# A change to a kernel

A Trainium2 kernel in Tile. Each change is traced through the code before it is run; then its result is given, and at the end why.

## The inputs

From the reference program:

~~~python
D_MODEL = 2048
BATCH = 1
SEQ = 256
DEPTH = 2
CHUNK = 64
RWKV_WIDTH = D_MODEL // 2
RWKV_HEAD = 64
RWKV_HEADS = RWKV_WIDTH // RWKV_HEAD
CONV_WIDTH = D_MODEL - RWKV_WIDTH
SHORT_CONV = 3
DECAY_LORA = 64
AAA_LORA = 64
MV_LORA = 32
GATE_LORA = 160
RWKV_COLS = 3 * RWKV_WIDTH + DECAY_LORA + AAA_LORA + GATE_LORA
EVEN_COLS = RWKV_COLS + 3 * CONV_WIDTH
GN_EPS = 64e-5
FOX_HEADS = 16
FOX_HEAD = D_MODEL // FOX_HEADS
Q_BLOCK = 128
ODD_COLS = 3 * D_MODEL + FOX_HEADS
D_FF = 5632
FFN_CONV = 3
LN_EPS = 1e-5
N_EVEN = (DEPTH + 1) // 2
N_ODD = DEPTH // 2
DN_ALPHA = (2 * DEPTH) ** 0.25
DN_BETA = (8 * DEPTH) ** -0.25
kernel_name = 'hybrid_rwkv7_shortconv_fox_convffn_deepnorm'
_drawn_inputs = setup_inputs
def setup_inputs(seed: int = 0) -> dict:
    key = jax.random.key(seed)
    ks = jax.random.split(key, 32)
    f32 = jnp.float32
    nrm = lambda k, shape, s: jax.random.normal(k, shape, f32) * s
    D, RW, CW = D_MODEL, RWKV_WIDTH, CONV_WIDTH
    ratio = jnp.linspace(0.0, 1.0, RW, dtype=f32)
    return {
        'x': nrm(ks[0], (BATCH, SEQ, D), 1.0),
        'ln_g': 1.0 + nrm(ks[1], (DEPTH, 2, D), 0.02),
        'ln_b': nrm(ks[2], (DEPTH, 2, D), 0.02),
        'ev_w_in': nrm(ks[3], (N_EVEN, D, EVEN_COLS), D ** -0.5),
        'ev_mu': jax.random.uniform(ks[4], (N_EVEN, RWKV_COLS), f32),
        'ev_w0': -6.5 + 5.0 * ratio ** 0.85 + nrm(ks[5], (N_EVEN, RW), 0.1),
        'ev_w2': nrm(ks[6], (N_EVEN, DECAY_LORA, RW), 0.1 * DECAY_LORA ** -0.5),
        'ev_a0': nrm(ks[7], (N_EVEN, RW), 0.1),
        'ev_a2': nrm(ks[8], (N_EVEN, AAA_LORA, RW), 0.5 * AAA_LORA ** -0.5),
        'ev_g2': nrm(ks[9], (N_EVEN, GATE_LORA, RW), GATE_LORA ** -0.5),
        'ev_k_k': 0.85 + nrm(ks[10], (N_EVEN, RW), 0.05),
        'ev_k_a': 1.0 + nrm(ks[11], (N_EVEN, RW), 0.05),
        'ev_r_k': -0.04 + nrm(ks[12], (N_EVEN, RWKV_HEADS, RWKV_HEAD), 0.05),
        'ev_lnx_g': 1.0 + nrm(ks[13], (N_EVEN, RW), 0.02),
        'ev_lnx_b': nrm(ks[14], (N_EVEN, RW), 0.02),
        'ev_v0': 1.0 + nrm(ks[15], (N_EVEN - 1, RW), 0.1),
        'ev_v1': nrm(ks[16], (N_EVEN - 1, RW, MV_LORA), RW ** -0.5),
        'ev_v2': nrm(ks[17], (N_EVEN - 1, MV_LORA, RW), MV_LORA ** -0.5),
        'ev_conv_w': nrm(ks[18], (N_EVEN, SHORT_CONV, CW), SHORT_CONV ** -0.5),
        'ev_w_out': nrm(ks[19], (N_EVEN, D, D), DN_BETA * D ** -0.5),
        'od_w_in': nrm(ks[20], (N_ODD, D, ODD_COLS), D ** -0.5),
        'od_b_f': jnp.linspace(1.0, 6.0, FOX_HEADS, dtype=f32) + nrm(ks[21], (N_ODD, FOX_HEADS), 0.1),
        'od_w_out': nrm(ks[22], (N_ODD, D, D), DN_BETA * D ** -0.5),
        'ff_w_up': nrm(ks[23], (DEPTH, D, 2 * D_FF), D ** -0.5),
        'ff_conv_w': nrm(ks[24], (DEPTH, FFN_CONV, 2 * D_FF), FFN_CONV ** -0.5),
        'ff_conv_b': nrm(ks[25], (DEPTH, 2 * D_FF), 0.02),
        'ff_w_down': nrm(ks[26], (DEPTH, D_FF, D), DN_BETA * D_FF ** -0.5),
    }
def setup_inputs(seed=0):
    import zlib
    import numpy as np
    out = dict(_drawn_inputs(seed))
    spreads = {}
    factors = {'ev_w2': 8.0,
     'ev_a0': 8.0,
     'ev_k_k': 8.0,
     'ev_k_a': 7.64,
     'ev_r_k': 3.786,
     'ev_lnx_g': 28.12,
     'ev_lnx_b': 28.443,
     'ff_conv_b': 6.597}
    for name, (base, spread) in spreads.items():
        noise = np.random.default_rng([zlib.crc32(name.encode()), seed]).standard_normal(out[name].shape)
        drawn = base * np.exp(spread * noise) if base else spread * noise
        out[name] = __import__('jax').numpy.asarray(drawn.astype(out[name].dtype))
    for name, factor in factors.items():
        out[name] = (out[name] * factor).astype(out[name].dtype)
    return out
~~~

## The kernel

This version passes the check below. Parts that the changes do not touch are left out, as marked.

~~~python
import math
from contextlib import ExitStack
import numpy as np
import concourse.bass as bass
from concourse import mybir
F32 = mybir.dt.float32
F32R = mybir.dt.float32r
AF = mybir.ActivationFunctionType
ALU = mybir.AluOpType
PSUM = bass.MemoryType.PSUM
P = 128
T = 256
HD = 64
CH = 64
NCK = T // CH
BASE = 16
FH = 128
LN_EPS = 1e-5
GN_EPS = 64e-5
ALPHA = 4 ** 0.25
NEG = -1e30
C_DEC = math.exp(-0.5)
PIECE = 4
CHUNK = 8
NUT, NY, NZ, ND, NRAW, NNI = 1, 2, 1, 1, 4, 3
AHEAD = 3
STEPS = 3
ROWS = 4
WAIT = (2, 4, 6, 22, 4)
FOXW = (4, 2, 2, 15)
ORDER = "rrc"
def even_order(nr, nc):
    n = dict(r=0, c=0)
    o = []
    while n["r"] < nr:
        k = ORDER[len(o) % len(ORDER)]
        o.append((k, n[k]))
        n[k] += 1
    return o + [("c", q) for q in range(n["c"], nc)]
def _cols(w, sel, pad=0):
    a = w[:, sel]
    if pad:
        a = np.concatenate([a, np.zeros((w.shape[0], pad), w.dtype)], axis=1)
    return a
def _wtiles(blocks):
    out = []
    for b in blocks:
        k = b.shape[0] // P
        out.append(b.reshape(k, P, P).transpose(1, 0, 2).reshape(P, k * P))
    return np.ascontiguousarray(np.stack(out))
def _vec(v):
    return v.reshape(-1, P).T
def _constants():
    c = {}
    c["ident"] = np.eye(P, dtype=np.float32)
    blk = np.zeros((P, P), np.float32)
    blk[:64, :64] = 1.0
    blk[64:, 64:] = 1.0
    c["blk"] = blk
    s = np.arange(P)[:, None] % CH
    t = np.arange(CH)[None, :]
# ... lines 62 to 64 left out
    c["eye"] = (s == t).astype(np.float32)
    c["off"] = (s // BASE > t // BASE).astype(np.float32)
    c["scan"] = np.tile((np.arange(T) % CH != 0).astype(np.float32), (P, 1))
    q = np.arange(P)[:, None]
# ... lines 69 to 71 left out
def _pack(d):
    offs, parts, o = {}, [], 0
    for n, a in d.items():
        a = np.ascontiguousarray(a)
        assert a.shape[0] == P
        offs[n] = (o, a.shape[1])
        o += a.shape[1]
        parts.append(a)
    return np.ascontiguousarray(np.concatenate(parts, axis=1)), offs
def layout(i):
    i = {n: np.asarray(a) for n, a in i.items()}
    D = i["x"].shape[2]
    KT = D // P
    RW = i["ev_w0"].shape[1]
    NR = RW // P
    CW = i["ev_conv_w"].shape[2]
    NCV = CW // P
    F = i["ff_w_down"].shape[1]
    NF = F // P
    H = i["od_b_f"].shape[1]
    cfg = dict(D=D, KT=KT, NR=NR, NCV=NCV, NF=NF, H=H)
    arr = {}
    arr["xt"] = np.ascontiguousarray(i["x"][0].T.reshape(KT, P, T).transpose(1, 0, 2).reshape(P, KT * T))
# ... lines 95 to 97 left out
    RC = R0 + 288
    bl = [w[:, R0:R0 + 128], w[:, R0 + 128:R0 + 256], np.tile(w[:, R0 + 256:RC], (1, 4))]
    mub = [mu[R0:R0 + 128], mu[R0 + 128:R0 + 256], np.tile(mu[R0 + 256:RC], 4)]
# ... lines 101 to 130 left out
    arr["g2b"] = np.tile(g2[P:], (4, 1))
# ... lines 132 to 146 left out
    arr["prm"], poff = _pack(prm)
    con = _constants()
    con["one"] = np.ones((P, 1), np.float32)
    con["lneps"] = np.full((P, 1), LN_EPS, np.float32)
    con["gneps"] = np.full((P, 1), GN_EPS, np.float32)
    keep = ("ident", "one", "lneps", "gneps")
    arr["con"], coff = _pack({n: con[n] for n in keep})
    arr["cone"], cfg["eoff"] = _pack({n: v for n, v in con.items() if n not in keep and n != "caus"})
    arr["caus"] = con["caus"]
    cfg["poff"] = poff
    cfg["coff"] = coff
    return arr, cfg
class Trunk:
    def __init__(self, tc, ctx, cfg, a, out):
# ... lines 161 to 163 left out
        self.mp = ctx.enter_context(tc.tile_pool(name="main", bufs=1))
        self.wp = ctx.enter_context(tc.tile_pool(name="wgt", bufs=1))
        self.tp = ctx.enter_context(tc.tile_pool(name="tmp", bufs=1))
        self.pg = ctx.enter_context(tc.tile_pool(name="pg", bufs=4, space=PSUM))
        self.pm = ctx.enter_context(tc.tile_pool(name="pm", bufs=4, space=PSUM))
# ... lines 169 to 172 left out
    def nm(self, s):
        self.uid += 1
        return f"{s}_{self.uid}"
    def tmp(self, cols=T, dt=F32, tag="tmp", bufs=8):
        return self.tp.tile([P, cols], dt, tag=tag, name=self.nm(tag), bufs=bufs)
    def psm(self):
        return self.pm.tile([P, 512], F32, tag="m", name=self.nm("psm"))
    def act(self, out, in_, func, bias=0.0, scale=1.0, **kw):
        return self.nc.scalar.activation(out=out, in_=in_, func=func, bias=bias, scale=scale, **kw)
    def nle(self, out, in_, func, bias=0.0, scale=1.0, **kw):
        i = self.act(out, in_, func, bias, scale, **kw)
        self.behind(i, self.fence)
        return i
    def behind(self, i, j):
        self.tc.add_manual_dep(i.ins, j.ins.name, mybir.DependencyInfo(
            mybir.DependencyClass.NoSync, mybir.DependencyReason.DATA), reason="table")
    def set_fence(self, after):
        self.fence = self.nc.scalar.preload_act_table_set("natural_log_exp_and_others")
        self.behind(self.fence, after)
    def stt(self, out, in0, scalar, in1, op0, op1):
        return self.nc.vector.scalar_tensor_tensor(out=out, in0=in0, scalar=scalar, in1=in1, op0=op0, op1=op1)
    def tt(self, out, in0, in1, op, eng=None):
        return (eng or self.nc.vector).tensor_tensor(out=out, in0=in0, in1=in1, op=op)
    def split(self, dst, src):
        self.nc.scalar.copy(out=dst[:, 0:T], in_=src)
        self.tt(dst[:, T:2 * T], src, dst[:, 0:T].bitcast(F32), ALU.subtract)
    def load(self, src, cols, view=None):
        raw = self.wp.tile([P, CHUNK * P], F32, tag="raw", name=self.nm("raw"), bufs=NRAW)
        dst = raw[:, 0:cols]
        self.nc.sync.dma_start(out=dst if view is None else view(dst), in_=src)
        return raw
    def halves(self, raw, o, n):
        nc = self.nc
        wh = self.wp.tile([P, PIECE * P], F32R, tag="wh", name=self.nm("wh"), bufs=6)
        wl = self.wp.tile([P, PIECE * P], F32R, tag="wl", name=self.nm("wl"), bufs=6)
        src = raw[:, o * P:(o + n) * P]
        nc.scalar.copy(out=wh[:, 0:n * P], in_=src)
        self.tt(wl[:, 0:n * P], src, wh[:, 0:n * P].bitcast(F32), ALU.subtract)
        return wh, wl
    def mms(self, p, hl, n, k0, xs, K, parts=()):
        nc = self.nc
        def mm(out, lhsT, rhs, start=False, stop=False):
            return nc.tensor.matmul(out, lhsT=lhsT, rhs=rhs, start=start, stop=stop)
        for k in range(n):
            x = xs[k0 + k]
            if k0 + k in parts:
                c = slice(k * P, (k + 1) * P)
                for q, (wh, wl) in zip(p, hl):
                    mm(q[:, 0:T], wh[:, c], x[:, 0:T], start=k0 + k == 0)
                    mm(q[:, T:2 * T], wl[:, c], x[:, 0:T])
                for q, (wh, wl) in zip(p, hl):
                    mm(q[:, T:2 * T], wh[:, c], x[:, T:2 * T])
                continue
            for q, (wh, wl) in zip(p, hl):
                c = slice(k * P, (k + 1) * P)
                i = nc.tensor.matmul(q, lhsT=wh[:, c], rhs=x[:, 0:2 * T], start=(k0 + k == 0), stop=False)
                if self.pending:
                    self.behind(i, self.lastsm)
                self.pending = False
                self.lastmm = nc.tensor.matmul(q[:, T:2 * T], lhsT=wl[:, c], rhs=x[:, 0:T], start=False, stop=(k0 + k == K - 1))
    def pump(self):
        self.now += 1
        n = 0
        for g in list(self.gens):
            if g[1] <= self.now:
                self.step(g)
                n += 1
                if n == STEPS:
                    break
    def step(self, g):
        self.lead = True
        try:
            g[1] = self.now + (next(g[0]) or 1)
        except StopIteration:
            self.gens.remove(g)
    def small(self, i):
        if self.lead:
            self.behind(i, self.lastmm)
            if self.lastsm is not None:
                self.behind(i, self.lastsm)
        self.lead = False
        self.lastsm = i
        self.pending = True
        return i
    def bank(self):
        return self.pg.tile([P, 2 * T], F32, tag="g", name=self.nm("psg"))
    def chunk(self, ps, w, j, k0, xs, one=False):
        K = len(xs)
        nk = min(CHUNK, K - k0)
        raw = self.load(w[j, :, k0 * P:(k0 + nk) * P], nk * P)
        for o in range(0, nk, PIECE):
# ... lines 264 to 270 left out
            for k in range(n):
                x, c = xs[k0 + o + k], slice(k * P, (k + 1) * P)
                for q, (m, h) in enumerate(((0, 0), (0, 1), (1, 0))):
                    self.nc.tensor.matmul(ps[:, 0:T], lhsT=hl[m][:, c], rhs=x[:, h * T:(h + 1) * T],
                                          start=k0 + o + k + q == 0, stop=k0 + o + k == K - 1 and q == 2)
    def gemm(self, w, j, xs, one=False):
        ps = self.bank()
        for k0 in range(0, len(xs), CHUNK):
            self.chunk(ps, w, j, k0, xs, one)
        return ps
    def gemm2(self, w, xs):
        ps = [self.bank(), self.bank()]
        ks = list(range(0, len(xs), CHUNK))
        for j in range(2):
            for k0 in ks[:-1]:
                self.chunk(ps[j], w, j, k0, xs)
        while self.gens:
            self.pump()
        for j in range(2):
            self.chunk(ps[j], w, j, ks[-1], xs)
        return ps
# ... lines 292 to 308 left out
        mm = self.nc.tensor.matmul
        def piece(k0):
            n = min(4, self.KT - k0)
            hl = []
            for j in (0, 2):
                raw = self.load(w[j:j + 2, :, k0 * P:(k0 + n) * P].rearrange("j p c -> p j c"), 2 * n * P,
                                lambda d: d.rearrange("p (j c) -> p j c", j=2))
                hl += [self.halves(raw, 0, n), self.halves(raw, n, n)]
            return n, hl
# ... lines 318 to 330 left out
    def evac_late(self, ps, out, scale):
        uv = self.tmp(2, tag="uv", bufs=4)
        self.nc.scalar.copy(out=uv, in_=ps[:, T:T + 2])
        self.tt(uv, uv, ps[:, T + 2:T + 4], ALU.add)
        t = self.tmp(tag="ev", bufs=2)
        self.stt(t, self.mean, uv[:, 0:1], ps[:, 0:T], ALU.mult, ALU.subtract)
        self.stt(t, t, -1.0, self.rstd, ALU.mult, ALU.mult)
        if scale is None:
            self.act(out, t, AF.Identity, bias=uv[:, 1:2])
        else:
            self.nc.vector.tensor_scalar(out=out, in0=t, scalar1=uv[:, 1:2], scalar2=scale, op0=ALU.add, op1=ALU.mult)
    def evac(self, ps, out, scale=None):
        if isinstance(ps, tuple):
            return self.evac_late(ps[0], out, scale)
        t = self.tmp(tag="ev", bufs=2)
        if scale is None:
            self.nc.scalar.copy(out=t, in_=ps[:, T:2 * T])
            self.tt(out, ps[:, 0:T], t, ALU.add)
        else:
            self.act(t, ps[:, T:2 * T], AF.Identity, scale=scale)
            self.stt(out, ps[:, 0:T], scale, t, ALU.mult, ALU.add)
    def proj_ln(self, w, xs, l, s, x, wn=None):
        with self.tc.tile_pool(name="z", bufs=1, reuse_waits="tile") as zp:
            return self._proj_ln(zp, w, xs, l, s, x, wn)
    def _proj_ln(self, zp, w, xs, l, s, x, wn):
        nc, KT = self.nc, self.KT
        NS = min(4, KT - 2)
        S = zp.tile([P, 2 * T], F32, tag="lnS", name=self.nm("lnS"), bufs=1)
        shift = None
        z, xp = [], []
        done = 0
        g, b = self.prm(f"lg{l}{s}"), self.prm(f"lb{l}{s}")
        if wn is not None:
            gb = zp.tile([P, KT, 4], F32R, tag="gb", name=self.nm("gb"), bufs=1)
# ... lines 365 to 386 left out
        for j in range(KT):
            zj = zp.tile([P, T], F32, tag="z", name=self.nm("z"), bufs=KT)
# ... lines 389 to 398 left out
            if j == NS:
                pt = self.psm()
                nc.tensor.matmul(pt[:, 0:T], lhsT=self.ones_s, rhs=S[:, 0:T], start=True, stop=True)
                shift = zp.tile([P, T], F32, tag="shift", name=self.nm("shift"), bufs=1)
# ... lines 403 to 419 left out
        def rest():
# ... lines 421 to 429 left out
            self.mean = self.mp.tile([P, T], F32, tag="mean", name=self.nm("mean"), bufs=1)
# ... lines 431 to 433 left out
            self.rstd = self.mp.tile([P, T], F32, tag="rstd", name=self.nm("rstd"), bufs=1)
            self.nle(var, var, AF.Ln, bias=self.con("lneps"))
            self.nle(self.rstd, var, AF.Exp, scale=-0.5)
        def apply(k, eng):
            c = slice(k, k + 1)
            t = z[k]
# ... lines 440 to 459 left out
        def hook(k0, n):
            if k0 == 0:
                rest()
            for k in range(k0, k0 + n):
                apply(k, nc.gpsimd)
        first = self.gemm4_late(wn, xp, hook)
        return nx, first
    def xtile(self):
        return self.mp.tile([P, 2 * T + 6], F32R, tag="x", name=self.nm("x"), bufs=self.KT)
    def con(self, n):
        if n in self.cfg["coff"]:
            o, c = self.cfg["coff"][n]
            return self.cn[:, o:o + c]
        o, c = self.cfg["eoff"][n]
        return self.cne[:, o:o + c]
    def prm(self, n):
        o, c = self.cfg["poff"][n]
        return self.pr[:, o:o + c]
    def start(self):
        nc = self.nc
        self.fence = nc.scalar.preload_act_table_set("exp_and_others")
        self.ones = self.mp.tile([P, P], F32, tag="ones", name="ones")
        nc.gpsimd.memset(self.ones, 1.0 / self.cfg["D"])
        self.ones_s = self.mp.tile([P, P], F32, tag="ones_s", name="ones_s")
        nc.gpsimd.memset(self.ones_s, 1.0 / (P * min(4, self.KT - 2)))
        self.pad = []
        for q in range(4):
            t = self.tmp(T + 2, tag=f"pad{q}", bufs=1)
            nc.gpsimd.memset(t[:, 0:2], 0.0)
            self.pad.append(t)
    def constants(self):
        nc, a = self.nc, self.a
        self.pr = self.mp.tile([P, a["prm"].shape[1]], F32, tag="prm", name="prm")
        nc.sync.dma_start(out=self.pr, in_=a["prm"])
        self.cn = self.mp.tile([P, a["con"].shape[1]], F32, tag="con", name="con")
        nc.sync.dma_start(out=self.cn, in_=a["con"])
    def even(self):
        tc, cfg, a = self.tc, self.cfg, self.a
        NR, NCV = cfg["NR"], cfg["NCV"]
        with tc.tile_pool(name="evm", bufs=1, reuse_waits="tile") as mpool:
            x, M = self.even_in(mpool)
            return self.proj_ln(a["w_evo"], M, 0, 0, x, a["w_up0"])
    def even_in(self, mpool):
        tc, nc, cfg, a = self.tc, self.nc, self.cfg, self.a
        NR, NCV, KT = cfg["NR"], cfg["NCV"], self.KT
        w = a["w_ev"]
        with ExitStack() as ctx:
            ep = ctx.enter_context(tc.tile_pool(name="even", bufs=1, reuse_waits="tile"))
            dp = ctx.enter_context(tc.tile_pool(name="evd", bufs=1, space=bass.MemoryType.DRAM))
            def et(shape, tag, bufs=1, dt=F32):
                return ep.tile([P] + shape, dt, tag=tag, name=self.nm(tag), bufs=bufs)
            def mt(dt):
                return mpool.tile([P, 2 * T], dt, tag="M", name=self.nm("M"), bufs=NR + NCV)
            self.et, self.dp = et, dp
            x = []
            def loadx(k0, n):
                raw = self.load(a["xt"][:, k0 * T:(k0 + n) * T], n * T)
                for k in range(n):
                    xt = self.xtile()
                    self.split(xt, raw[:, k * T:(k + 1) * T])
                    x.append(xt)
            first = self.gemm4(w, x, loadx)
            self.constants()
            def const(n):
                t = et([a[n].shape[1]], n)
                nc.sync.dma_start(out=t, in_=a[n])
                return t
            self.cne = const("cone")
            w2a2 = self.load(a["w2a2"], NR * P)
            nmu = et([3 + 3 * (NR + NCV)], "nmu")
            nc.gpsimd.tensor_scalar(out=nmu, in0=self.prm("mu"), scalar1=-1.0, scalar2=1.0, op0=ALU.mult, op1=ALU.add)
            half = {}
            for n, m, o in (("w0", 0.5, 0.0), ("a0", 0.5, 0.0), ("k_a", 0.5, 0.0), ("k_a", -0.5, 1.0)):
                q = n if o == 0.0 else "n" + n
                half[q] = et([NR], "h" + q)
                nc.gpsimd.tensor_scalar(out=half[q], in0=self.prm(n), scalar1=m, scalar2=o, op0=ALU.mult, op1=ALU.add)
            self.half = half
            self.inv = []
            zero = et([2 * CH], "zero")
            nc.gpsimd.memset(zero, 0.0)
            for q in range(2):
                Ld = dp.tile([NCK, P, CH], F32, tag=f"Ld{q}", name=f"Ld{q}")
                Ud = dp.tile([NCK, P, 2, CH], F32, tag=f"Ud{q}", name=f"Ud{q}")
                nc.gpsimd.dma_start(out=Ud.rearrange("c p q t -> p c (q t)"), in_=zero.unsqueeze(1).broadcast_to([P, NCK, 2 * CH]))
                self.inv.append((Ld, Ud))
            npad = [0]
            def padded(ps):
                t = self.pad[npad[0] % 4]
                npad[0] += 1
                self.evac(ps, t[:, 2:T + 2])
                return t
            mu = self.prm("mu")
            def shifted(ps, j, out):
                t = padded(ps)
                q = self.tmp()
                self.act(q, t[:, 2:T + 2], AF.Identity, scale=nmu[:, j:j + 1])
                return self.stt(out, t[:, 1:T + 1], mu[:, j:j + 1], q, ALU.mult, ALU.add)
            L = et([T], "bon", AHEAD)
            shifted(first[0], 0, L)
            self.act(L[0:64], L[0:64], AF.Tanh)
            G = self.tmp(), self.tmp()
            for g, ps, q in zip(G, first[1:3], (1, 2)):
                shifted(ps, q, g)
                self.act(g, g, AF.Tanh, scale=0.5)
                nc.gpsimd.tensor_scalar(out=g, in0=g, scalar1=0.5, scalar2=0.5, op0=ALU.mult, op1=ALU.add)
            Ga = et([2, NCK, CH], "UT", NUT).rearrange("p n c t -> p (n c t)").bitcast(F32R)
            self.split(Ga, G[0])
            Gb = et([NCK, CH], "Y", NY).rearrange("p c t -> p (c t)").bitcast(F32R)
            nc.scalar.copy(out=Gb, in_=G[1])
            for r in (slice(32, 64), slice(96, 128)):
                self.tt(Gb[r], G[1][r], Gb[r].bitcast(F32), ALU.subtract)
            lora, gates = [], []
            def loras():
                yield 2
                for p in range(NR):
                    t = mt(F32)
                    for q, n in enumerate(("w0", "a0")):
# ... lines 577 to 580 left out
                    lora.append(t)
                    if p < NR - 1:
                        yield
                self.set_fence(tanh)
                ga = self.load(a["g2a"], NR * P)
                gb = self.load(a["g2b"], NR * P)
                for o in range(0, NR, PIECE):
                    n = min(PIECE, NR - o)
                    gh, gl = self.halves(ga, o, n)
                    bh, bl = self.halves(gb, o, n)
                    nc.gpsimd.tensor_copy(out=bh[64:P, 0:n * P], in_=bl[64:P, 0:n * P].bitcast(F32))
                    yield 2
                    for p in range(n):
                        ps = self.psm()
# ... lines 595 to 597 left out
                        for q, (lhsT, rhs) in enumerate(k):
                            self.small(nc.tensor.matmul(ps[:, 0:T], lhsT=lhsT, rhs=rhs, start=q == 0, stop=q == len(k) - 1))
                        gate = et([T], "gate", NR)
                        nc.scalar.copy(out=gate, in_=ps[:, 0:T])
                        gates.append(gate)
                        yield
            self.gates = gates
            self.gens.append([loras(), 0])
            self.step(self.gens[0])
            M = [None] * (NR + NCV)
            def pair(p, j):
                rkv = []
                for q in range(3):
                    ps = first[3] if j + q == 3 else self.gemm(w, j + q, x)
                    t = et([T], f"rkv{q}", 2)
                    dve = shifted(ps, j + q, t)
                    rkv.append(t)
                return rkv, dve
            def conv(p, j):
                pb, pc, ph = [self.gemm(w, j + q, x) for q in range(3)]
                gb = self.tmp()
                self.evac(pb, gb)
                gc = self.tmp()
                self.evac(pc, gc)
                hh = self.tmp()
                self.evac(ph, hh)
                u = self.pad[npad[0] % 4]
                npad[0] += 1
                dve = self.tt(u[:, 2:T + 2], gc, hh, ALU.mult)
                c = self.tmp()
                self.act(c, u[:, 2:T + 2], AF.Identity, scale=self.prm("sc2")[:, p:p + 1])
                self.stt(c, u[:, 1:T + 1], self.prm("sc1")[:, p:p + 1], c, ALU.mult, ALU.add)
                self.stt(c, u[:, 0:T], self.prm("sc0")[:, p:p + 1], c, ALU.mult, ALU.add)
                self.tt(c, c, gb, ALU.mult)
                M[NR + p] = mt(F32R)
                self.split(M[NR + p], c)
                return dve
            def done(p):
                M[p] = mt(F32R)
                return M[p]
            for n, (kind, p) in enumerate(even_order(NR, NCV)):
                j = 3 + 3 * n
                if kind == "r":
                    rkv = pair(p, j)[0]
                    while len(lora) < NR:
                        self.pump()
                    self.gens.append([self.rwkv(p, rkv, lora[p], done), 0])
                else:
                    conv(p, j)
            while self.gens:
                self.pump()
            return x, M
    def rwkv(self, p, rkv, lora, done):
        nc, et = self.nc, self.et
        r, k, v = rkv
        pc = slice(p, p + 1)
        HV = (slice(0, 64), slice(64, 128))
        HS = tuple((n, h, HV[1 - n]) for n, h in enumerate(HV))
        def c3(t):
            return t.rearrange("p (c t) -> p c t", c=NCK)
        def mm(out, lhsT, rhs, start=True, stop=True):
            return self.small(nc.tensor.matmul(out, lhsT=lhsT, rhs=rhs, start=start, stop=stop))
        def tr(out, x, h, at=0):
            i = self.con("ident")[h, h]
            if at:
                return mm(out, x, i)
            return self.small(nc.tensor.transpose(out=out, in_=x, identity=i))
        sq = et([T], "etmp", 4)
        self.act(sq, k, AF.Square, scale=self.prm("k_k")[:, pc])
        tw, ta = lora[:, 0:T], lora[:, T:2 * T]
        sw = et([T], "sw")
        nc.vector.tensor_scalar(out=sw, in0=tw, scalar1=0.5, scalar2=0.5, op0=ALU.mult, op1=ALU.add)
        cs = et([T], "cs")
        nc.vector.tensor_tensor_scan(out=cs, data0=self.con("scan"), data1=sw, initial=0.0, op0=ALU.mult, op1=ALU.add)
        self.tt(sw, cs, sw, ALU.subtract, nc.gpsimd)
        einc = et([T], "einc")
        self.nle(einc, cs, AF.Exp, scale=-C_DEC)
        self.nle(sw, sw, AF.Exp, scale=-C_DEC)
        self.nle(cs, cs, AF.Exp, scale=C_DEC)
        eexc, einv = sw, cs
        f = et([T], "etmp", 4)
        self.act(f, ta, AF.Identity, bias=self.half["nk_a"][:, pc], scale=self.half["k_a"][:, pc])
        kf = et([T], "kf")
        self.tt(kf, k, f, ALU.mult, nc.gpsimd)
        yield WAIT[0]
        psn = self.psm()
        mm(psn[:, 0:T], self.con("blk"), sq)
        rn = et([T], "etmp", 4)
        nc.vector.tensor_scalar(out=rn, in0=psn[:, 0:T], scalar1=1e-24, scalar2=None, op0=ALU.max)
        self.nle(rn, rn, AF.Ln)
        self.nle(rn, rn, AF.Exp, scale=-0.5)
        kn = et([T], "etmp", 4)
        self.stt(kn, k, self.prm("k_k")[:, pc], rn, ALU.mult, ALU.mult)
        ar = et([NCK, 2, CH], "ar", AHEAD)
        bk = et([NCK, 2, CH], "bk")
        for n, h, o in HS:
            self.tt(ar[h, :, 1 - n, :], c3(r[h]), c3(einc[h]), ALU.mult)
            self.tt(bk[h, :, 1 - n, :], c3(kf[h]), c3(einv[h]), ALU.mult)
        for n, h, o in HS:
            self.stt(ar[h, :, n, :], c3(kn[h]), -1.0, c3(eexc[h]), ALU.mult, ALU.mult)
        self.stt(kn, ta, 1.0, kn, ALU.add, ALU.mult)
        for n, h, o in HS:
            self.stt(bk[h, :, n, :], c3(kn[h]), 0.5, c3(einv[h]), ALU.mult, ALU.mult)
        rk = et([T], "etmp", 4)
        self.stt(rk, r, self.prm("r_k")[:, pc], kf, ALU.mult, ALU.mult)
        pend = et([NCK], "pend", AHEAD)
        nc.scalar.copy(out=pend, in_=c3(einc)[:, :, CH - 1])
        yield WAIT[1]
        pm = [self.psm().rearrange("p (c f) -> p c f", c=NCK) for _ in HV]
        for c in range(NCK):
            for n, h, o in HS:
                mm(pm[n][:, c], bk[h, c], ar[h, c])
        eye = self.con("eye").unsqueeze(1).broadcast_to([P, NCK, CH])
        m = []
        ni = et([NCK, CH], "ni", NNI)
        for n, h, o in HS:
            t = et([NCK, 2, CH], f"m{n}", AHEAD)
            mask = self.con("mq")[:, n * 128:n * 128 + 128].unsqueeze(1).broadcast_to([P, NCK, 2 * CH])
            self.tt(t.rearrange("p c q t -> p c (q t)"), pm[n], mask, ALU.mult)
            self.tt(ni[h], t[h, :, n], eye[h], ALU.add, nc.gpsimd)
            nc.gpsimd.tensor_copy(out=t[h, :, n], in_=ar[h, :, n])
            m.append(t)
        Ld, Ud = self.inv[p % 2]
        DQ = nc.sync, nc.scalar
        NB = CH // BASE
        nb = 2 * NCK
        DQ[0].dma_start(out=Ld.rearrange("c p f -> p c f"), in_=ni)
        X = et([2, BASE, BASE], "D", ND)
        lv = Ld.rearrange("c (h b t) (e s) -> b e (c h) t s", h=2, b=NB, e=NB)
        for b in range(NB):
            DQ[0].dma_start(out=X[b * nb:(b + 1) * nb, 0], in_=lv[b, b])
        yield
        sv = et([2, NCK, CH], "sv", AHEAD)
        tok = et([2, NCK, CH], "tok", AHEAD)
        pt = [self.psm() for _ in HV]
        for c in range(NCK):
            cc = slice(c * CH, (c + 1) * CH)
            for n, h, o in HS:
                tr(pt[n][:, cc], bk[h, c].rearrange("p q t -> p (q t)"), h)
            for n, h, o in HS:
                tr(pt[n][o, T + c * CH:T + (c + 1) * CH], v[h, cc], h, o.start)
        for n, h, o in HS:
            nc.scalar.copy(out=tok[:, n].rearrange("p c t -> p (c t)"), in_=pt[n][:, 0:T])
            nc.scalar.copy(out=sv[o, n], in_=c3(pt[n][o, T:2 * T]))
        yield
        psb = self.psm()
        mm(psb[:, 0:T], self.con("blk"), rk)
        bon = et([T], "bon", AHEAD)
        self.tt(bon, psb[:, 0:T], v, ALU.mult)
        self.act(bon, bon, AF.Identity, bias=self.prm("lnx_b")[:, pc])
        yield WAIT[2]
        n = NB * nb
        A = X[0:n, 0]
        for i in range(1, BASE - 1):
            j = BASE - 1 - i
            pr = et([BASE * BASE // 4], "pr", 2)[0:n, 0:i * j].rearrange("p (a b) -> p a b", a=i)
            self.tt(pr, A[:, 0:i, i:i + 1].broadcast_to([n, i, j]), A[:, i:i + 1, i + 1:].broadcast_to([n, i, j]), ALU.mult)
            self.tt(A[:, 0:i, i + 1:], A[:, 0:i, i + 1:], pr, ALU.add)
            if i % ROWS == 0:
                yield
        nc.vector.tensor_copy(out=X[0:n, 1], in_=A.rearrange("p a b -> p b a"))
        uv = Ud.rearrange("c (h b r) q (e t) -> b e (c h) q r t", h=2, b=NB, e=NB)
        for b in range(NB):
            for q in range(2):
                DQ[q].dma_start(out=uv[b, b][:, q], in_=X[b * nb:(b + 1) * nb, q])
        UT = et([2, NCK, CH], "UT", NUT)
        DQ[0].dma_start(out=UT, in_=Ud.rearrange("c p q t -> p q c t"))
        yield WAIT[3]
        psz = self.psm()
        for c in range(NCK):
            for n, h, o in HS:
                mm(psz[h, c * CH:(c + 1) * CH], ni[h, c], UT[h, 1, c])
        Z = ni
        off = self.con("off").unsqueeze(1).broadcast_to([P, NCK, CH])
        self.tt(Z, c3(psz[:, 0:T]), off, ALU.mult)
        yield
        U = UT[:, 0]
        for q in range(NB - 1):
            psu = self.psm()
            for c in range(NCK):
                for n, h, o in HS:
                    mm(psu[h, c * CH:(c + 1) * CH], Z[h, c], U[h, c])
            U = et([NCK, CH], "Y", NY)
            self.tt(U, c3(psu[:, 0:T]), UT[:, 0], ALU.add)
            yield
        pr = self.psm()
        py = pr[:, T:2 * T]
        for c in range(NCK):
            cc = slice(c * CH, (c + 1) * CH)
            for n, h, o in HS:
                q = slice(0, P) if c else o
                mm(pr[h, cc], m[n][q, c, n], sv[q, n, c])
            if c:
                for n, h, o in HS:
                    mm(py[h, cc], ar[h, c, 1 - n], sv[h, n, c], stop=False)
            R = et([HD], "R", 3)
            nc.scalar.copy(out=R, in_=pr[:, cc])
            yield
            psa = self.psm()
            for n, h, o in HS:
                mm(psa[h, 0:64], U[h, c], R[h])
            if 0 < c < NCK - 1:
                ps = self.psm()
                for n, h, o in HS:
                    mm(ps[h, 0:64], self.con("ident")[h, h], sv[h, n, c], stop=False)
            for n, h, o in HS:
                nc.scalar.copy(out=sv[h, n, c], in_=psa[h, 0:64])
            yield
            if c == 0:
                ps = self.psm()
            if c < NCK - 1:
                for n, h, o in HS:
                    mm(ps[h, 0:64], tok[:, n, c], sv[:, n, c], start=c == 0)
            for n, h, o in HS:
                mm(py[h, cc], m[n][:, c, 1 - n], sv[:, n, c], start=c == 0)
            if c < NCK - 1:
                for n, h, o in HS:
                    nc.scalar.mul(out=sv[h, n, c + 1], in_=ps[h, 0:64], mul=pend[h, c:c + 1])
                yield
        def bc(t):
            return t.unsqueeze(2).broadcast_to([P, NCK, CH])
        AX = mybir.AxisListType.X
        y = et([NCK, CH], "y", 2)
        nc.scalar.copy(out=y, in_=c3(py))
        st = et([2, NCK], "gst", 2)
        nc.vector.tensor_reduce(out=st[:, 0], in_=y, axis=AX, op=ALU.add)
        nc.vector.tensor_scalar(out=st[:, 0], in0=st[:, 0], scalar1=1.0 / HD, scalar2=None, op0=ALU.mult)
        self.tt(y, y, bc(st[:, 0]), ALU.subtract)
        sq = et([NCK, CH], "etmp", 4)
        self.act(sq, y, AF.Square)
        nc.vector.tensor_reduce(out=st[:, 1], in_=sq, axis=AX, op=ALU.add)
        self.nle(st[:, 1], st[:, 1], AF.Ln, bias=self.con("gneps"), scale=1.0 / HD)
        self.nle(st[:, 1], st[:, 1], AF.Exp, scale=-0.5)
        self.tt(y, y, bc(st[:, 1]), ALU.mult)
        yield WAIT[4]
        pst = self.psm()
        for c in range(NCK):
            for n, h, o in HS:
                tr(pst[h, c * CH:(c + 1) * CH], y[h, c], h, h.start)
        yt = et([T], "etmp", 4)
        self.stt(yt, pst[:, 0:T], self.prm("lnx_g")[:, pc], bon, ALU.mult, ALU.add)
        self.tt(yt, self.gates[p], yt, ALU.mult)
        self.split(done(p), yt)
    def odd(self, x, first):
        tc, nc, cfg, a = self.tc, self.nc, self.cfg, self.a
        H = cfg["H"]
        w = a["w_od"]
        sc = FH ** -0.5
        with ExitStack() as mctx:
            mpool = mctx.enter_context(tc.tile_pool(name="odm", bufs=1, reuse_waits="tile"))
            M = [mpool.tile([P, 2 * T], F32R, tag="M", name=self.nm("M"), bufs=H) for _ in range(H)]
            with self.tc.tile_pool(name="odd", bufs=1, reuse_waits="tile") as op:
                self.odd_in(x, first, M, op)
                return self.proj_ln(a["w_odo"], M, 1, 0, x, a["w_up1"])
    def odd_in(self, x, first, M, op):
        tc, nc, cfg, a = self.tc, self.nc, self.cfg, self.a
        H = cfg["H"]
        w = a["w_od"]
        sc = FH ** -0.5
        with ExitStack() as ctx:
            dp = ctx.enter_context(tc.tile_pool(name="oddd", bufs=1, space=bass.MemoryType.DRAM))
            def ot(shape, tag, bufs, dt=F32):
                return op.tile([P] + shape, dt, tag=tag, name=self.nm(tag), bufs=bufs)
            caus = ot([P], "caus", 1)
            nc.gpsimd.dma_start(out=caus, in_=a["caus"])
            f = ot([T], "f", 1)
            self.evac(first[0], f)
            f = f[0:H]
            nc.vector.tensor_scalar(out=f, in0=f, scalar1=self.prm("b_f")[0:H], scalar2=None, op0=ALU.add)
            e = ot([T], "e", 1)[0:H]
            self.act(e, f, AF.Abs)
            self.nle(e, e, AF.Exp, scale=-1.0)
            self.nle(e, e, AF.Ln, bias=self.con("one")[0:H])
            self.stt(f, f, 0.0, e, ALU.min, ALU.subtract)
            on = ot([T], "on", 1)[0:H]
            nc.gpsimd.memset(on, 1.0)
            cum = ot([T], "cum", 1)[0:H]
            nc.vector.tensor_tensor_scan(out=cum, data0=on, data1=f, initial=0.0, op0=ALU.mult, op1=ALU.add)
            ncum = ot([T], "ncum", 1)[0:H]
            nc.vector.tensor_scalar(out=ncum, in0=cum, scalar1=-1.0, scalar2=None, op0=ALU.mult)
            cd = dp.tile([H, T], F32, tag="cd", name="cd")
            nc.sync.dma_start(out=cd, in_=ncum)
            B = ot([H, T], "B", 1)
# ... lines 881 to 883 left out
            for q in range(2):
                nc.tensor.matmul(pq[:, q * H:(q + 1) * H], lhsT=cum[:, q * P:(q + 1) * P],
                                 rhs=self.con("ident")[0:H, 0:H], start=True, stop=True)
            cq = ot([2, H], "cq", 1)
            nc.scalar.copy(out=cq.rearrange("p a h -> p (a h)"), in_=pq[:, 0:2 * H])
            def head(h, qT, kT, vs):
                b3 = ot([3 * P], "b3", 2)
                self.tt(b3[:, 0:P], B[:, h, 0:P], caus, ALU.add, nc.gpsimd)
                nc.gpsimd.tensor_copy(out=b3[:, P:2 * P], in_=B[:, h, 0:P])
                self.tt(b3[:, 2 * P:3 * P], B[:, h, P:2 * P], caus, ALU.add, nc.gpsimd)
                yield FOXW[3] if h == 0 else 1
                pl = self.psm()
                self.small(nc.tensor.matmul(pl[:, 0:P], lhsT=qT[:, 0:P], rhs=kT[:, 0:P], start=True, stop=True))
                self.small(nc.tensor.matmul(pl[:, P:3 * P], lhsT=qT[:, P:2 * P], rhs=kT, start=True, stop=True))
                s = ot([3 * P], "s", 2)
                st = ot([6], "st", 3)
                for b, c in enumerate((slice(0, P), slice(P, 3 * P))):
                    self.stt(s[:, c], b3[:, c], cq[:, b, h:h + 1], pl[:, c], ALU.add, ALU.add)
                    nc.vector.reduce_max(out=st[:, b:b + 1], in_=s[:, c], axis=mybir.AxisListType.X)
                nc.vector.tensor_scalar(out=st[:, 0:2], in0=st[:, 0:2], scalar1=-1.0, scalar2=None, op0=ALU.mult)
                for b, c in enumerate((slice(0, P), slice(P, 3 * P))):
                    self.nle(s[:, c], s[:, c], AF.Exp, bias=st[:, b:b + 1], accum_out=st[:, 2 + b:3 + b])
                nc.vector.reciprocal(out=st[:, 4:6], in_=st[:, 2:4])
                for b, c in enumerate((slice(0, P), slice(P, 3 * P))):
                    nc.vector.tensor_scalar(out=s[:, c], in0=s[:, c], scalar1=st[:, 4 + b:5 + b], scalar2=None, op0=ALU.mult)
# ... lines 909 to 916 left out
                V = ot([T], "V", 2)
# ... lines 918 to 929 left out
            def column(j):
                return first[j] if j < 4 else self.gemm(w, j, x)
# ... lines 932 to 943 left out
    def ffn(self, x, grp, l):
        tc, nc, cfg, a = self.tc, self.nc, self.cfg, self.a
        NF = cfg["NF"]
        w = a[f"w_up{l}"]
        with ExitStack() as ctx:
            fp = ctx.enter_context(tc.tile_pool(name="ffn", bufs=1, reuse_waits="tile"))
            pad = self.pad
            cpr = fp.tile([P, 8 * NF], F32, tag="cpr", name=self.nm("cpr"))
# ... lines 952 to 954 left out
            def post(f, ps):
# ... lines 956 to 968 left out
                ht = fp.tile([P, 2 * T], F32R, tag="h", name=self.nm("h"), bufs=NF)
# ... lines 970 to 982 left out
def build(tc, cfg, a, out):
    with ExitStack() as ctx:
        t = Trunk(tc, ctx, cfg, a, out)
        t.start()
        t.ffn(*t.odd(*t.ffn(*t.even(), 0)), 1)
def kernel(**inputs):
# ... lines 989 to 994 left out
    for n, v in arr.items():
        arrays[f"in_{n}_dram"] = v
        a[n] = nc.dram_tensor(f"in_{n}_dram", v.shape, mybir.dt.from_np(v.dtype), kind="ExternalInput").ap()
    out = nc.dram_tensor("out_0_dram", (cfg["KT"], P, T), F32, kind="ExternalOutput").ap()
# ... lines 999 to 1004 left out
~~~

## The check

Each version is built for the chip and then run in the instruction-level simulator with its race detector on. The run must end, and the outputs must be finite and agree with the reference within bounds. A version can fail by a data race, a semaphore race, a deadlock, NaN or inf, wrong values, a read of memory that it has not written, or a refusal by the build. The simulator fills memory that was never written with NaN and refuses most reads of bytes that still belong to an earlier tile. Tile gives a tile its slot at its first write; tiles of one tag take their slots in the order in which the code first writes them, while other ready work may be reordered; a deadlock over slots is found when the kernel is built.

## Change 1, to the kernel above

~~~diff
--- before.py
+++ after.py
@@ -23,7 +23,12 @@
 PIECE = 4
 CHUNK = 8
 NUT, NY, NZ, ND, NRAW, NNI = 1, 2, 1, 1, 4, 3
-AHEAD = 3
+EV, ZV = 2, 0
+PL = ''
+PW = 0
+NR1, NR2 = 1, 1
+W2 = (1, 1, 1, 1)
+AHEAD = 4
 STEPS = 3
 ROWS = 4
 WAIT = (2, 4, 6, 22, 4)
@@ -191,11 +196,13 @@
         self.behind(self.fence, after)
     def stt(self, out, in0, scalar, in1, op0, op1):
         return self.nc.vector.scalar_tensor_tensor(out=out, in0=in0, scalar=scalar, in1=in1, op0=op0, op1=op1)
+    def pe(self, k):
+        return self.nc.gpsimd if k in PL else self.nc.vector
     def tt(self, out, in0, in1, op, eng=None):
         return (eng or self.nc.vector).tensor_tensor(out=out, in0=in0, in1=in1, op=op)
-    def split(self, dst, src):
+    def split(self, dst, src, eng=None):
         self.nc.scalar.copy(out=dst[:, 0:T], in_=src)
-        self.tt(dst[:, T:2 * T], src, dst[:, 0:T].bitcast(F32), ALU.subtract)
+        self.tt(dst[:, T:2 * T], src, dst[:, 0:T].bitcast(F32), ALU.subtract, eng)
     def load(self, src, cols, view=None):
         raw = self.wp.tile([P, CHUNK * P], F32, tag="raw", name=self.nm("raw"), bufs=NRAW)
         dst = raw[:, 0:cols]
@@ -207,7 +214,9 @@
         wl = self.wp.tile([P, PIECE * P], F32R, tag="wl", name=self.nm("wl"), bufs=6)
         src = raw[:, o * P:(o + n) * P]
         nc.scalar.copy(out=wh[:, 0:n * P], in_=src)
-        self.tt(wl[:, 0:n * P], src, wh[:, 0:n * P].bitcast(F32), ALU.subtract)
+        self.nh = getattr(self, "nh", 0) + 1
+        eng = nc.gpsimd if PW and 8 < self.nh < 350 and self.nh % PW == 0 else None
+        self.tt(wl[:, 0:n * P], src, wh[:, 0:n * P].bitcast(F32), ALU.subtract, eng)
         return wh, wl
     def mms(self, p, hl, n, k0, xs, K, parts=()):
         nc = self.nc
@@ -525,6 +534,8 @@
                 nc.sync.dma_start(out=t, in_=a[n])
                 return t
             self.cne = const("cone")
+            self.blk = et([P], "blk", 1, F32R)
+            nc.scalar.copy(out=self.blk, in_=self.con("blk"))
             w2a2 = self.load(a["w2a2"], NR * P)
             nmu = et([3 + 3 * (NR + NCV)], "nmu")
             nc.gpsimd.tensor_scalar(out=nmu, in0=self.prm("mu"), scalar1=-1.0, scalar2=1.0, op0=ALU.mult, op1=ALU.add)
@@ -623,14 +634,14 @@
                 self.evac(ph, hh)
                 u = self.pad[npad[0] % 4]
                 npad[0] += 1
-                dve = self.tt(u[:, 2:T + 2], gc, hh, ALU.mult)
+                dve = self.tt(u[:, 2:T + 2], gc, hh, ALU.mult, self.pe('i'))
                 c = self.tmp()
                 self.act(c, u[:, 2:T + 2], AF.Identity, scale=self.prm("sc2")[:, p:p + 1])
                 self.stt(c, u[:, 1:T + 1], self.prm("sc1")[:, p:p + 1], c, ALU.mult, ALU.add)
                 self.stt(c, u[:, 0:T], self.prm("sc0")[:, p:p + 1], c, ALU.mult, ALU.add)
-                self.tt(c, c, gb, ALU.mult)
+                self.tt(c, c, gb, ALU.mult, self.pe('j'))
                 M[NR + p] = mt(F32R)
-                self.split(M[NR + p], c)
+                self.split(M[NR + p], c, self.pe('k'))
                 return dve
             def done(p):
                 M[p] = mt(F32R)
@@ -662,11 +673,17 @@
             if at:
                 return mm(out, x, i)
             return self.small(nc.tensor.transpose(out=out, in_=x, identity=i))
+        def parts(t):
+            q = et([2 * T], "part", 1, F32R)
+            self.split(q, t, nc.gpsimd)
+            return q
         sq = et([T], "etmp", 4)
         self.act(sq, k, AF.Square, scale=self.prm("k_k")[:, pc])
+        if NR1:
+            sq = parts(sq)
         tw, ta = lora[:, 0:T], lora[:, T:2 * T]
         sw = et([T], "sw")
-        nc.vector.tensor_scalar(out=sw, in0=tw, scalar1=0.5, scalar2=0.5, op0=ALU.mult, op1=ALU.add)
+        self.pe('a').tensor_scalar(out=sw, in0=tw, scalar1=0.5, scalar2=0.5, op0=ALU.mult, op1=ALU.add)
         cs = et([T], "cs")
         nc.vector.tensor_tensor_scan(out=cs, data0=self.con("scan"), data1=sw, initial=0.0, op0=ALU.mult, op1=ALU.add)
         self.tt(sw, cs, sw, ALU.subtract, nc.gpsimd)
@@ -681,7 +698,11 @@
         self.tt(kf, k, f, ALU.mult, nc.gpsimd)
         yield WAIT[0]
         psn = self.psm()
-        mm(psn[:, 0:T], self.con("blk"), sq)
+        if NR1:
+            for q in range(2):
+                mm(psn[:, 0:T], self.blk, sq[:, q * T:(q + 1) * T], start=q == 0, stop=q == 1)
+        else:
+            mm(psn[:, 0:T], self.con("blk"), sq)
         rn = et([T], "etmp", 4)
         nc.vector.tensor_scalar(out=rn, in0=psn[:, 0:T], scalar1=1e-24, scalar2=None, op0=ALU.max)
         self.nle(rn, rn, AF.Ln)
@@ -691,8 +712,8 @@
         ar = et([NCK, 2, CH], "ar", AHEAD)
         bk = et([NCK, 2, CH], "bk")
         for n, h, o in HS:
-            self.tt(ar[h, :, 1 - n, :], c3(r[h]), c3(einc[h]), ALU.mult)
-            self.tt(bk[h, :, 1 - n, :], c3(kf[h]), c3(einv[h]), ALU.mult)
+            self.tt(ar[h, :, 1 - n, :], c3(r[h]), c3(einc[h]), ALU.mult, self.pe('b'))
+            self.tt(bk[h, :, 1 - n, :], c3(kf[h]), c3(einv[h]), ALU.mult, self.pe('c'))
         for n, h, o in HS:
             self.stt(ar[h, :, n, :], c3(kn[h]), -1.0, c3(eexc[h]), ALU.mult, ALU.mult)
         self.stt(kn, ta, 1.0, kn, ALU.add, ALU.mult)
@@ -700,6 +721,8 @@
             self.stt(bk[h, :, n, :], c3(kn[h]), 0.5, c3(einv[h]), ALU.mult, ALU.mult)
         rk = et([T], "etmp", 4)
         self.stt(rk, r, self.prm("r_k")[:, pc], kf, ALU.mult, ALU.mult)
+        if NR2:
+            rk = parts(rk)
         pend = et([NCK], "pend", AHEAD)
         nc.scalar.copy(out=pend, in_=c3(einc)[:, :, CH - 1])
         yield WAIT[1]
@@ -741,7 +764,11 @@
             nc.scalar.copy(out=sv[o, n], in_=c3(pt[n][o, T:2 * T]))
         yield
         psb = self.psm()
-        mm(psb[:, 0:T], self.con("blk"), rk)
+        if NR2:
+            for q in range(2):
+                mm(psb[:, 0:T], self.blk, rk[:, q * T:(q + 1) * T], start=q == 0, stop=q == 1)
+        else:
+            mm(psb[:, 0:T], self.con("blk"), rk)
         bon = et([T], "bon", AHEAD)
         self.tt(bon, psb[:, 0:T], v, ALU.mult)
         self.act(bon, bon, AF.Identity, bias=self.prm("lnx_b")[:, pc])
@@ -755,7 +782,7 @@
             self.tt(A[:, 0:i, i + 1:], A[:, 0:i, i + 1:], pr, ALU.add)
             if i % ROWS == 0:
                 yield
-        nc.vector.tensor_copy(out=X[0:n, 1], in_=A.rearrange("p a b -> p b a"))
+        self.pe('d').tensor_copy(out=X[0:n, 1], in_=A.rearrange("p a b -> p b a"))
         uv = Ud.rearrange("c (h b r) q (e t) -> b e (c h) q r t", h=2, b=NB, e=NB)
         for b in range(NB):
             for q in range(2):
@@ -769,8 +796,8 @@
                 mm(psz[h, c * CH:(c + 1) * CH], ni[h, c], UT[h, 1, c])
         Z = ni
         off = self.con("off").unsqueeze(1).broadcast_to([P, NCK, CH])
-        self.tt(Z, c3(psz[:, 0:T]), off, ALU.mult)
-        yield
+        self.tt(Z, c3(psz[:, 0:T]), off, ALU.mult, nc.gpsimd if ZV else None)
+        yield W2[0]
         U = UT[:, 0]
         for q in range(NB - 1):
             psu = self.psm()
@@ -778,8 +805,17 @@
                 for n, h, o in HS:
                     mm(psu[h, c * CH:(c + 1) * CH], Z[h, c], U[h, c])
             U = et([NCK, CH], "Y", NY)
-            self.tt(U, c3(psu[:, 0:T]), UT[:, 0], ALU.add)
-            yield
+            if EV == 0:
+                self.tt(U, c3(psu[:, 0:T]), UT[:, 0], ALU.add)
+            elif EV == 1:
+                self.tt(U, c3(psu[:, 0:T]), UT[:, 0], ALU.add, nc.gpsimd)
+            elif EV == 2:
+                nc.scalar.copy(out=U, in_=c3(psu[:, 0:T]))
+                self.tt(U, U, UT[:, 0], ALU.add, nc.gpsimd)
+            elif EV == 3:
+                self.tt(U[:, 0:2], c3(psu[:, 0:T])[:, 0:2], UT[:, 0, 0:2], ALU.add)
+                self.tt(U[:, 2:4], c3(psu[:, 0:T])[:, 2:4], UT[:, 0, 2:4], ALU.add, nc.gpsimd)
+            yield W2[0]
         pr = self.psm()
         py = pr[:, T:2 * T]
         for c in range(NCK):
@@ -792,7 +828,7 @@
                     mm(py[h, cc], ar[h, c, 1 - n], sv[h, n, c], stop=False)
             R = et([HD], "R", 3)
             nc.scalar.copy(out=R, in_=pr[:, cc])
-            yield
+            yield W2[1]
             psa = self.psm()
             for n, h, o in HS:
                 mm(psa[h, 0:64], U[h, c], R[h])
@@ -802,7 +838,7 @@
                     mm(ps[h, 0:64], self.con("ident")[h, h], sv[h, n, c], stop=False)
             for n, h, o in HS:
                 nc.scalar.copy(out=sv[h, n, c], in_=psa[h, 0:64])
-            yield
+            yield W2[2]
             if c == 0:
                 ps = self.psm()
             if c < NCK - 1:
@@ -813,7 +849,7 @@
             if c < NCK - 1:
                 for n, h, o in HS:
                     nc.scalar.mul(out=sv[h, n, c + 1], in_=ps[h, 0:64], mul=pend[h, c:c + 1])
-                yield
+                yield W2[3]
         def bc(t):
             return t.unsqueeze(2).broadcast_to([P, NCK, CH])
         AX = mybir.AxisListType.X
@@ -822,13 +858,13 @@
         st = et([2, NCK], "gst", 2)
         nc.vector.tensor_reduce(out=st[:, 0], in_=y, axis=AX, op=ALU.add)
         nc.vector.tensor_scalar(out=st[:, 0], in0=st[:, 0], scalar1=1.0 / HD, scalar2=None, op0=ALU.mult)
-        self.tt(y, y, bc(st[:, 0]), ALU.subtract)
+        self.tt(y, y, bc(st[:, 0]), ALU.subtract, self.pe('e'))
         sq = et([NCK, CH], "etmp", 4)
         self.act(sq, y, AF.Square)
         nc.vector.tensor_reduce(out=st[:, 1], in_=sq, axis=AX, op=ALU.add)
         self.nle(st[:, 1], st[:, 1], AF.Ln, bias=self.con("gneps"), scale=1.0 / HD)
         self.nle(st[:, 1], st[:, 1], AF.Exp, scale=-0.5)
-        self.tt(y, y, bc(st[:, 1]), ALU.mult)
+        self.tt(y, y, bc(st[:, 1]), ALU.mult, self.pe('f'))
         yield WAIT[4]
         pst = self.psm()
         for c in range(NCK):
@@ -836,8 +872,8 @@
                 tr(pst[h, c * CH:(c + 1) * CH], y[h, c], h, h.start)
         yt = et([T], "etmp", 4)
         self.stt(yt, pst[:, 0:T], self.prm("lnx_g")[:, pc], bon, ALU.mult, ALU.add)
-        self.tt(yt, self.gates[p], yt, ALU.mult)
-        self.split(done(p), yt)
+        self.tt(yt, self.gates[p], yt, ALU.mult, self.pe('g'))
+        self.split(done(p), yt, self.pe('h'))
     def odd(self, x, first):
         tc, nc, cfg, a = self.tc, self.nc, self.cfg, self.a
         H = cfg["H"]
~~~

### Trace

1. The diff, hunk by hunk.
   - Constants: `AHEAD = 4` gives a fourth slot to tags `bon`, `ar`, `pend`, `m0`, `m1`, `sv` and `tok`. New knobs are `EV = 2`, `ZV = 0`, `PL = ''`, `PW = 0`, `NR1 = NR2 = 1` and `W2` all 1.
   - `pe`, `split` and `halves` gain an engine choice.
   - `even_in`: new `blk` tile `[128,128]` F32R, copied from `con("blk")`.
   - `conv`: three ops pass through `pe`.
   - `rwkv`: new tag `part`, one slot of `[128,512]` F32R, written twice per pass, for `sq` and for `rk`. The `psn` and `psb` matmuls become hi/lo pairs.
   - The U evacuation becomes a ScalarE copy plus a GpSimd add. The yields take values from `W2`.

2. Knobs. With `PL = ''`, `k in PL` is false for every letter, so `pe` returns `nc.vector` everywhere. `PW = 0` makes `eng` None. `ZV = 0` keeps the Z multiply on VectorE, which matters because it reads `psz` in PSUM. `yield 1` and a bare `yield` agree through `next(g[0]) or 1`. All of these leave the earlier behaviour in place.

3. Is `self.blk` written before its readers, and from written bytes? `self.cne = const("cone")` loads the constants. The second line after it copies `con("blk")`, which is in `eoff` because `blk` is not in `keep`. `et` accepts the fourth argument as `dt`. The first reader is `psn` in `rwkv`, generated much later. The operands are F32R on both sides, like the `wh`/`xs` pairs. Closed.

4. Are the hi/lo sums right? `split` writes `q[:,0:T]` by a ScalarE copy to F32R and `q[:,T:2T]` as source minus that. `psn` takes q=0 with start, then q=1 with stop, over the same 256 columns. blk·hi + blk·lo equals blk·source closely, and blk holds exact zeros and ones. Only columns 0 to 255 of one fresh bank are used, so one group is open there. Wrong values are not seen here.

5. Does GpSimd touch PSUM? For EV 2 the lines are `nc.scalar.copy(out=U, in_=c3(psu[:, 0:T]))` and `self.tt(U, U, UT[:, 0], ALU.add, nc.gpsimd)`. The add reads `U` and `UT`, both SBUF, shapes `[128,4,64]`. The Trainium skill's PSUM page bars GpSimd from PSUM, and the branches that would break this (EV 1 and 3) are not taken. In `parts`, the GpSimd subtract reads `etmp` and `part`, also SBUF. ScalarE write, GpSimd update and PE read are tile dependences that receive waits. Legal.

6. Can one `part` slot deadlock? Take pass p starting at pump t0. `sq` is split at t0 and read by `psn` at t0+2. Later in that same step `rk` is split, and its write waits only for `psn`, which precedes it. After `WAIT[1]` = 4 come t0+6 (pm) and t0+7 (transposes), and `psb` reads `rk` at t0+8. Pass p+1 must not place `psn` ahead of `psb` of pass p, because `small` chains the matmuls. A pair is three gemms of four pieces; the pump call is in left-out lines of `chunk`. At one pump per piece, p+1 starts at t0+12, after t0+8. Even at six pumps per pair, its `psn` falls at t0+8, and `for g in list(self.gens)` steps the older pass first. The last pass has no successor. No cycle appears in the printed lines.

7. Is a slot of `etmp` held longer? `sq` and `rk` are now last read by `parts` rather than by PE, so they are released sooner. The neighbouring ScalarE work is the `Square`, then the copy; that order is forced by data.

8. Space. Growth per partition is bon 1024, ar 2048, m0 and m1 4096, sv 2048, tok 2048 and pend 16, which is 11280. Adding blk 512 and part 2048 gives 13840 bytes. That is not small, so the total is formed with KT 16, NR 8 and NCV 8.
   - `main`: x 16×2072 = 33152; ones and ones_s 1024; prm about 260 columns = 1040 (mu 51, seven vectors of 8, sc 24, LN 128, b_f 1); con 131 columns = 524; mean and rstd 2048. Sum 37788.
   - `wgt`: raw 4×4096 = 16384; wh and wl 6×2048 each = 24576. Sum 40960.
   - `tmp`: tmp 8192; ev 2048; uv 32; pads 4×1032 = 4128. Sum 14400.
   - `evm`: M 16×2048 = 32768.

9. The `even` pool after the change.
   - bon 4096; cone 768 columns = 3072 (blk 128, mq 256, eye 64, off 64, scan 256); nmu 204; halves 128; zero 512. Running sum 8012.
   - UT 2048, Y 2048, gate 8192, rkv 6144. Running sum 26444.
   - etmp 4096; sw, cs, einc and kf 4096. Running sum 34636.
   - ar 8192, bk 2048, pend 64. Running sum 44940.
   - ni 3072, m0 and m1 16384, D 2048. Running sum 66444.
   - sv 8192, tok 8192. Running sum 82828.
   - pr 512, R 768, y 2048, gst 64. Running sum 86220.
   - blk 512, part 2048. Total 88780.

10. Sum: 37788 + 40960 + 14400 + 32768 + 88780 = 214696 bytes. The Trainium skill's SBUF page gives 224 KiB active less 16 KiB of DMA scratch, about 208 KiB = 212992 bytes. The version is 1704 bytes over; before the change it was 200856 and fitted.

11. Can the overrun be an artefact? All these pools are open at once: `main`, `wgt` and `tmp` for the whole kernel, and `evm` around `even`. Slot padding only adds. The one large item not written during `even` is mean and rstd, 2048 bytes, first written in `rest`. If the builder keeps no room for them before then, the sum is 212648 before padding, 344 bytes inside. They belong to the always-open `main` pool, which ordinarily holds room for its tags throughout. The prm and cone widths rest partly on left-out lines of `layout` and `_constants`, so the margin is thin both ways.

12. Weighing. Ordering, engine rules, values and the `part` slot all close. The open fault is capacity: a fourth slot for seven tags together with `part` and `blk` takes the even phase past the usable bytes. It would be met at build, ahead of any simulation. The forecast is a refusal for lack of space, held with moderate confidence because the mean and rstd reservation decides it.

Verdict before the run: the build refuses it (chance of passing: 45 in 100).

### Result

The version was refused by the build.

~~~text
ValueError: Not enough space for pool "even" with 86.78125 kb per partition, max_allocated=0 in MemoryType.SB. There was 84.53125 kb per partition left
  Pool allocated at kernel.py:516
  line 1036, in kernel: build(tc, cfg, a, out)
  line 1020, in build: with ExitStack() as ctx:
~~~

## Trying a fix

Step 10 of the trace found this fault with a smaller excess. The message asks 86.78125 kb for pool "even" against 84.53125 left, so 2304 bytes must go. `AHEAD = 4` set it off; returning `sv` and `tok` to three slots frees 4096 and keeps the other five tags at four.

~~~diff
--- before.py
+++ after.py
@@ -751,6 +751,6 @@
             DQ[0].dma_start(out=X[b * nb:(b + 1) * nb, 0], in_=lv[b, b])
         yield
-        sv = et([2, NCK, CH], "sv", AHEAD)
-        tok = et([2, NCK, CH], "tok", AHEAD)
+        sv = et([2, NCK, CH], "sv", AHEAD - 1)
+        tok = et([2, NCK, CH], "tok", AHEAD - 1)
         pt = [self.psm() for _ in HV]
         for c in range(NCK):
~~~

Pool "even" falls by 4 kb to 82.78125 kb, which leaves 1.75 kb of the 84.53125. `sv` and `tok` had three slots before the change under the same yields, so their reuse should bring no new deadlock. The risk left is what the refusal hid: the single `part` slot, the F32R sums over `blk`, and the GpSimd add on `U`. The trace closes all three in the printed lines, so a pass is likely. Chance of passing: 86 in 100.

The patched version passed the check.

The run confirms that the smaller pool fits and that the version passes the simulator with its race detector on; it was not run on a chip. The patch cures the excess and gives up the fourth slot of `sv` and `tok`, and with it some room to run ahead. "`AHEAD = 4` set it off" is half of it: without `blk` and `part` the pool would need 86304 bytes and fit. Leaving both tiles out is another mend: it frees 2560 bytes against 2304, and neither tile alone is enough. "The trace closes all three in the printed lines" is too strong: step 6 places the `part` slot by the pump call, which is in left-out lines of `chunk`.

## Why change 1 failed

The rule is that, where no tile is placed with `offset=`, the slots of every tag in a pool, times their size, must fit in what the pools already open leave. It comes from the build's refusal.

Two parts of the change enlarge the pool: the fourth slots add 11280 bytes before rounding, and `blk` and `part` add 2560. Neither alone passes the limit: with the slots but without the two tiles, 256 bytes would be spare. Before the change every one of the seven tags had three slots and neither tile existed, so the pool fitted.

On a chip. The build refuses this version, so no program exists and nothing reaches a chip.

The trace in hindsight. The forecast was right. Steps 8 to 10 decided it by adding up the pools in bytes.

Step 9, "Total 88780": the message's figure is 88864 bytes. The 84 missing bytes match rounding each slot to 32 bytes: `nmu` 204 to 224, and `pend` four slots of 16 to 128, where the step has "pend 64".

Step 8 leaves its slots unrounded too: `uv` has four slots of 8 bytes, which take 128 bytes and not 32, and an `x` slot of 2072 bytes takes 2080.

Step 10, "1704 bytes over": the message gives 2304.

Step 11 left open whether `mean` and `rstd` are reserved early. If the limit is about 212,800, the other pools hold about 126,200 bytes, above the trace's 125916, which includes those two tiles, so they are likely reserved. The width of `prm` rested partly on left-out lines.

The refusal kept the ordering and value checks of steps 2 to 7 from being run on this version. The patched version keeps `blk`, `part` and the GpSimd add on `U`, and it passed.

To carry over. When a change raises a slot count or adds a tile in SBUF, add up every SBUF pool open at that moment in bytes per partition, each slot rounded up to a multiple of 32, against the usable bytes of an SBUF partition.
